# A change to a kernel

A Trainium2 kernel in Tile for eight cores. Each change is traced through the code before it is run; then its result is given, and at the end why.

## The inputs

From the reference program:

~~~python
D_MODEL = 1024
BATCH = 1
SEQ = 1024
DEPTH = 1
N_MIXERS = 2
FNET_GROUPS = 8
FNET_GROUP_DIM = D_MODEL // FNET_GROUPS
DIFF_HEADS = 8
DK = D_MODEL // (2 * DIFF_HEADS)
DV = 2 * DK
QK_WIDTH = DIFF_HEADS * 2 * DK
V_WIDTH = DIFF_HEADS * DV
Q_BLOCK = 128
ALIBI_MAX_BIAS = 8.0
D_FF = 2816
CONV_WIDTH = 3
LN_EPS = 1e-5
ALPHA = (2.0 * DEPTH) ** 0.25
BETA = (8.0 * DEPTH) ** -0.25
kernel_name = "hybrid_fnet_diffattn_encoder"
_drawn_inputs = setup_float32
def setup_float32(seed: int = 0) -> dict:
    key = jax.random.key(0)
    keys = iter(jax.random.split(key, 64))
    def nrm(shape, scale):
        return jax.random.normal(next(keys), shape, jnp.float32) * scale
    def gain(n):
        return 1.0 + nrm((n,), 0.02)
    d = {}
    d["x"] = nrm((BATCH, SEQ, D_MODEL), 1.0)
    d["c"] = nrm((BATCH, D_MODEL), 1.0)
    def ada(prefix):
        d[prefix + "ada_w"] = nrm((D_MODEL, 6 * D_MODEL), 0.5 * D_MODEL ** -0.5)
        d[prefix + "ada_b"] = nrm((6 * D_MODEL,), 0.01)
    def ln(name):
        d[name + "_g"] = gain(D_MODEL)
        d[name + "_b"] = nrm((D_MODEL,), 0.01)
    def ffn(prefix):
        d[prefix + "ffn_w_up"] = nrm((D_MODEL, 2 * D_FF), BETA * D_MODEL ** -0.5)
        d[prefix + "ffn_conv_w"] = nrm((CONV_WIDTH, 2 * D_FF), CONV_WIDTH ** -0.5)
        d[prefix + "ffn_conv_b"] = nrm((2 * D_FF,), 0.01)
        d[prefix + "ffn_w_down"] = nrm((D_FF, D_MODEL), BETA * D_FF ** -0.5)
    ada("l0_")
    d["l0_fnet_w_out"] = nrm((D_MODEL, D_MODEL), BETA * D_MODEL ** -0.5)
    ln("l0_ln_mix")
    ffn("l0_")
    ln("l0_ln_ffn")
    ada("l1_")
    w_qk = nrm((D_MODEL, 2 * QK_WIDTH), D_MODEL ** -0.5)
    w_v = nrm((D_MODEL, V_WIDTH), BETA * D_MODEL ** -0.5)
    d["l1_attn_w_in"] = jnp.concatenate([w_qk, w_v], axis=1)
    d["l1_attn_lambda_q1"] = nrm((DK,), 0.1)
    d["l1_attn_lambda_k1"] = nrm((DK,), 0.1)
    d["l1_attn_lambda_q2"] = nrm((DK,), 0.1)
    d["l1_attn_lambda_k2"] = nrm((DK,), 0.1)
    d["l1_attn_subln_g"] = gain(DV)
    d["l1_attn_w_out"] = nrm((V_WIDTH, D_MODEL), BETA * V_WIDTH ** -0.5)
    ln("l1_ln_mix")
    ffn("l1_")
    ln("l1_ln_ffn")
    return d
def setup_float32(seed=0):
    import zlib
    import numpy as np
    out = dict(_drawn_inputs(seed))
    spreads = {}
    factors = {'l0_ada_b': 8.0,
     'l0_ln_mix_g': 7.338,
     'l0_ln_mix_b': 14.852,
     'l0_ffn_conv_b': 64.0,
     'l0_ln_ffn_g': 8.004,
     'l0_ln_ffn_b': 16.336,
     'l0_ffn_w_up': 3.813,
     'l0_ffn_conv_w': 3.782,
     'l0_ffn_w_down': 3.751}
    for name, (base, spread) in spreads.items():
        noise = np.random.default_rng([zlib.crc32(name.encode()), seed]).standard_normal(out[name].shape)
        drawn = base * np.exp(spread * noise) if base else spread * noise
        out[name] = __import__('jax').numpy.asarray(drawn.astype(out[name].dtype))
    for name, factor in factors.items():
        out[name] = (out[name] * factor).astype(out[name].dtype)
    return out
def setup_inputs():
    return {k: jnp.asarray(v).astype(jnp.bfloat16) for k, v in setup_float32(0).items()}
~~~

## The kernel

This version passes the check below.

~~~python
import math
import numpy as np
import ml_dtypes
import concourse.bass as bass
from concourse import mybir
from concourse.libnrt import (
    TRN2_NUM_CORES_PER_NODE,
    PhysicalAddress,
    get_dma_mask_from_physical,
    logical_to_physical_core_id,
)
BF = mybir.dt.bfloat16
F32 = mybir.dt.float32
AF = mybir.ActivationFunctionType
OP = mybir.AluOpType
MESH = ("core_a", "core_b", "hbm")
G8 = [list(range(8))]
D = 1024
FF = 2816
FS = FF // 8
CH = [(0, 128), (128, 128)]
EPS = 1e-5
ALPHA = 2.0 ** 0.25
def input_shard_spec():
    return {"x": (None, MESH, None), "l0_ada_b": (None,)}
def _tables():
    s = np.arange(256)[:, None]
    m = np.arange(128)[None, :]
    ang = lambda k: 2 * np.pi * ((s * k) % 1024) / 1024
    blocks = []
    for r in (1, 3, 0, 2):
        c, sn = np.cos(ang(4 * m + r)), np.sin(ang(4 * m + r))
        if r == 0:
            sn[:, 0] = np.cos(ang(np.array([[512]])))[:, 0]
        blocks += [c, sn]
    seq = np.stack(blocks, axis=1).reshape(2, 128, 8, 128).transpose(1, 0, 2, 3)
    d = np.arange(128)
    a2 = 2 * np.pi * ((d[:, None] * d[None, :]) % 128) / 128
    norm = 1.0 / math.sqrt(1024 * 128)
    ch = np.concatenate([np.cos(a2) * norm, -np.sin(a2) * norm, np.sin(a2) * norm, np.eye(128)], axis=1)
    bf = ml_dtypes.bfloat16
    return np.ascontiguousarray(seq).astype(bf), ch.astype(bf)
def kernel(tc, ins, outs):
    nc = tc.nc
    seq_np, ch_np = _tables()
    seq_d = nc.inline_tensor(seq_np, name="dft_seq")
    ch_d = nc.inline_tensor(ch_np, name="dft_ch")
    NOSYNC = mybir.DependencyInfo(mybir.DependencyClass.NoSync, mybir.DependencyReason.DATA)
    SYNC = mybir.DependencyInfo(mybir.DependencyClass.Sync, mybir.DependencyReason.DATA)
    ET = mybir.EngineType
    with tc.sbuf_pool(name="sb", bufs=1) as p, tc.psum_pool(name="ps", bufs=1) as pp:
        T = lambda shape, dt, name, tag=None: p.tile(shape, dt, name=name, tag=tag or name)
        P = lambda shape, bank, name, dt=F32: pp.tile(shape, dt, name=name, tag=name, offset=bank * 2048)
        last = [None]
        after = [None]
        def load(out, in_):
            i = nc.sync.dma_start(out=out, in_=in_).ins
            if last[0] is not None:
                tc.add_manual_dep(i, last[0].name, NOSYNC, reason="load order")
            if after[0] is not None:
                tc.add_manual_dep(i, after[0].name, SYNC, reason="load start")
                after[0] = None
            last[0] = i
            return i
        hx = T([128, 8, 128], BF, "hx")
        fr = T([128, 8, 128], BF, "fr")
        ma = [T([128, 8, 3], F32, f"ma{i}") for i in range(2)]
        hall = [[T([128, 8, n, 64], BF, f"hall{a}{j}") for j, n in enumerate((2, 2, 4))] for a in range(2)]
        gr = [T([128, 8, 128], BF, f"gr{t}") for t in range(2)] + [T([128, 6, 128], BF, "gr2")]
        al = T([128, 4, 8, 256], BF, "al")
        def main(cc):
            sems = iter(cc.sems)
            def send(out, src, pattern, kind, **sizes):
                s = next(sems)
                inc = cc.remote_dma_broadcast_einops(out, src, remote_sem=s, **{kind: pattern}, sizes=sizes or None)
                return lambda: cc.wait_inc(s, inc, acquire=[out])
            A2A = ("R p S f -> S p R f", "rearrange")
            AG = ("R p f -> S p R f", "repeat")
            x = T([128, D], BF, "x")
            for h in range(2):
                nc.scalar.dma_start(out=x[:, h * 512:(h + 1) * 512], in_=ins["x"][0, :, h * 512:(h + 1) * 512])
            c8 = T([8, 128], BF, "c8")
            nc.scalar.dma_start(out=c8[:], in_=ins["c"][0].rearrange("(k p) -> k p", p=128))
            chm = T([128, 512], BF, "chm")
            nc.scalar.dma_start(out=chm[:], in_=ch_d[:, :])
            cd, ident = chm[:, 0:128], chm[:, 384:512]
            seq = T([128, 2, 8, 128], BF, "seq")
            eps_t = T([128, 2], F32, "eps_t")
            nc.vector.memset(eps_t[:, 0:1], EPS)
            nc.vector.memset(eps_t[:, 1:2], EPS / (ALPHA * ALPHA))
            warm = T([128, 2], F32, "warm")
            nc.scalar.activation(out=warm[:, 0:1], in_=eps_t[:, 0:1], func=AF.Sqrt)
            pid = nc.sync.partition_id()
            vpid = nc.vector.partition_id()
            ada = ins["l0_ada_w"].rearrange("(k p) n -> p k n", p=128)
            adb = ins["l0_ada_b"]
            aw = {}
            ab = [T([128, 3], BF, f"ab{i}") for i in range(2)]
            def load_ada(i, between=None):
                aw[i] = T([128, 8, 384], BF, f"aw{i}", tag="aw")
                for h in range(2):
                    if h and between:
                        load_gm(between)
                    load(aw[i][:, 4 * h:4 * h + 4], ada[:, 4 * h:4 * h + 4, bass.ds(pid * 384 + i * 3072, 384)])
                load(ab[i][:], adb[bass.ds(pid * 384 + i * 3072, 384)].rearrange("(q p) -> p q", p=128))
            load_ada(0)
            load(seq[:, :, 0:2], seq_d[:, :, 0:2])
            dz = T([128, 512], BF, "dz")
            nc.vector.memset(dz[:], 0.0)
            def spin(n, bank, rhs=None):
                if n == 0:
                    return
                t = P([128, 512], bank, f"spin{len(spins)}")
                spins.append(t)
                for _ in range(n):
                    nc.tensor.matmul(t[:], dz[:, 0:128], dz[:] if rhs is None else rhs, start=True, stop=True)
            spins = []
            spin(11, 7)
            st = T([128, 2, 6], F32, "st0")
            for h in range(2):
                nc.vector.bn_stats(out=st[:, h, :], in_=x[:, h * 512:(h + 1) * 512])
            mv0 = T([128, 2], F32, "mv0")
            rs0 = T([128, 1], F32, "rs0")
            nc.vector.bn_aggr(out=mv0[:], in_=st[:])
            nc.scalar.activation(out=rs0[:], in_=mv0[:, 1:2], func=AF.Sqrt, bias=eps_t[:, 0:1])
            nc.vector.reciprocal(out=rs0[:], in_=rs0[:])
            hn = T([128, D], BF, "hn")
            hn_i = nc.vector.tensor_scalar(out=hn[:], in0=x[:], scalar1=mv0[:, 0:1], scalar2=rs0[:], op0=OP.subtract, op1=OP.mult).ins
            wait_hx = send(hx[:], hn[:].rearrange("p (s f) -> p s f", s=8), *A2A)
            s8 = T([8, 128], BF, "s8")
            nc.scalar.activation(out=s8[:], in_=c8[:], func=AF.Silu)
            cps = P([128, 8], 6, "cps", BF)
            nc.tensor.transpose(cps[:], s8[:], chm[0:8, 384:392])
            cs = T([128, 8], BF, "cs")
            nc.scalar.copy(out=cs[:], in_=cps[:])
            nc.scalar.activation(out=warm[:, 0:1], in_=eps_t[:, 0:1], func=AF.Sqrt)
            rotf = T([128, 256], F32, "rotf")
            nc.scalar.copy(out=rotf[:, 0:128], in_=ident)
            nc.scalar.copy(out=rotf[:, 128:256], in_=ident)
            rot = lambda lanes: rotf[:, lanes:lanes + 128]
            after[0] = hn_i
            load(seq[:, :, 2:4], seq_d[:, :, 2:4])
            load(seq[:, :, 4:8], seq_d[:, :, 4:8])
            wo = T([128, 8, D], BF, "wo")
            wod = ins["l0_fnet_w_out"].rearrange("(g p) n -> p g n", p=128)
            def load_wo(*parts):
                for g, h0, *h1 in parts:
                    c = slice(512 * h0, 512 * (h1[0] if h1 else h0 + 1))
                    load(wo[:, g, c], wod[:, g, c])
            load_wo((0, 0, 2), (1, 0))
            def ada_matmuls(i, bank):
                mps = P([128, 3], bank, f"mps{i}")
                for q in range(3):
                    for k in range(8):
                        nc.tensor.matmul(mps[:, q:q + 1], aw[i][:, k, q * 128:(q + 1) * 128], cs[:, k:k + 1], start=(k == 0), stop=(i == 0 and k == 7))
                    if i:
                        nc.tensor.matmul(mps[:, q:q + 1], ident, ab[i][:, q:q + 1], start=False, stop=True)
                return mps
            def ada_vectors(i, mps):
                mo = T([128, 3], F32, f"mo{i}")
                if i:
                    mo_i = nc.scalar.copy(out=mo[:], in_=mps[:]).ins
                else:
                    mo_i = nc.vector.tensor_tensor(out=mo[:], in0=mps[:], in1=ab[i][:], op=OP.add).ins
                return ma[i][:].rearrange("p r q -> p (r q)"), send(ma[i][:], mo[:], *AG), mo_i
            mps = ada_matmuls(0, 7)
            spin(2, 6)
            wait_hx()
            he = T([128, 4, 128], BF, "he")
            ho = T([128, 4, 128], BF, "ho")
            nb = T([128, 2, 128], BF, "nb")
            hee = T([128, 2, 128], BF, "hee")
            heo = T([128, 2, 128], BF, "heo")
            nc.vector.tensor_tensor(out=ho[:], in0=hx[:, 0:4], in1=hx[:, 4:8], op=OP.subtract)
            nc.vector.tensor_tensor(out=nb[:], in0=hx[:, 6:8], in1=hx[:, 2:4], op=OP.subtract)
            ma1, wait_ma1, mo_i = ada_vectors(0, mps)
            after[0] = mo_i
            load_wo((1, 1), (2, 0, 2), (3, 0, 2), (4, 0, 2), (5, 0))
            nc.vector.tensor_tensor(out=he[:], in0=hx[:, 0:4], in1=hx[:, 4:8], op=OP.add)
            nc.vector.tensor_tensor(out=hee[:], in0=he[:, 0:2], in1=he[:, 2:4], op=OP.add)
            nc.vector.tensor_tensor(out=heo[:], in0=he[:, 0:2], in1=he[:, 2:4], op=OP.subtract)
            a_, b_ = ho[:, 0:2], ho[:, 2:4]
            Pt = T([128, 514], BF, "Pt")
            Qt = T([128, 514], BF, "Qt")
            nc.gpsimd.memset(Qt[:, 0:514:512], 0.0)
            C1, S1, C3, S3, C0, S0, C2, S2 = range(8)
            plans = [
                ("po", 0, [[(a_, C1), (nb, S1)], [(a_, C3), (b_, S3)]]),
                ("qo", 1, [[(a_, S1), (b_, C1)], [(a_, S3), (nb, C3)]]),
                ("ee", 2, [[(hee, C0)], [(hee, S0)]]),
                ("eo", 3, [[(heo, C2)], [(heo, S2)]]),
            ]
            sc1 = T([128, 1], F32, "sc1")
            shv = T([128, 1], BF, "shv")
            chs = T([128, 384], BF, "chs")
            for nm, bank, groups in plans:
                ps = P([128, 2, 128], bank, nm)
                for q, terms in enumerate(groups):
                    mm = [(src, tb, i) for src, tb in terms for i in range(2)]
                    for n, (src, tb, i) in enumerate(mm):
                        nc.tensor.matmul(ps[:, q, :], src[:, i, :], seq[:, i, tb, :], start=(n == 0), stop=(n == len(mm) - 1))
                t4 = lambda t: t[:, 0:512].rearrange("p (m q) -> p q m", q=4)
                if nm == "po":
                    nc.scalar.copy(out=t4(Pt)[:, 1::2, :], in_=ps[:])
                elif nm == "qo":
                    nc.vector.tensor_copy(out=t4(Qt)[:, 1::2, :], in_=ps[:])
                elif nm == "ee":
                    nc.vector.tensor_copy(out=Pt[:, 0:512:4], in_=ps[:, 0, :])
                    nc.vector.tensor_copy(out=Pt[:, 512:513], in_=ps[:, 1, 0:1])
                    nc.vector.tensor_copy(out=Qt[:, 4:512:4], in_=ps[:, 1, 1:128])
                else:
                    nc.scalar.copy(out=Pt[:, 2:512:4], in_=ps[:, 0, :])
                    nc.scalar.copy(out=Qt[:, 2:512:4], in_=ps[:, 1, :])
            wait_ma1()
            nc.vector.tensor_scalar(out=sc1[:], in0=ma1[:, bass.ds(vpid + 8, 1)], scalar1=1.0, scalar2=None, op0=OP.add)
            nc.vector.tensor_scalar(out=shv[:], in0=ma1[:, bass.ds(vpid, 1)], scalar1=1024.0, scalar2=None, op0=OP.mult)
            nc.vector.tensor_scalar(out=chs[:], in0=chm[:, 0:384], scalar1=sc1[:], scalar2=None, op0=OP.mult)
            fT = T([128, D], BF, "fT")
            fq = [P([128, 256], bank, f"fq{j}") for j, bank in enumerate((4, 6, 5, 7))]
            cols = (slice(0, 256), slice(256, 512), slice(512, 256, -1), slice(256, 0, -1))
            for j, sl in enumerate(cols):
                nc.tensor.matmul(fq[j][:], chs[:, 0:128], Pt[:, sl], start=True, stop=False)
                if j == 0:
                    nc.tensor.matmul(fq[0][:, 0:1], cd, shv[:], start=False, stop=False)
            for j, sl in enumerate(cols):
                nc.tensor.matmul(fq[j][:], chs[:, 128:256] if j < 2 else chs[:, 256:384], Qt[:, sl], start=False, stop=True)
            for j in range(4):
                o = fT[:, 256 * j:256 * j + 256]
                if j % 2:
                    nc.scalar.copy(out=o, in_=fq[j][:])
                else:
                    ft_i = nc.vector.tensor_copy(out=o, in_=fq[j][:]).ins
            wait_fr = send(fr[:], fT[:].rearrange("p (s f) -> p s f", s=8), *A2A)
            def gate_columns(i, col):
                gc = T([128, 8], BF, f"gc{i}")
                nc.vector.tensor_scalar(out=gc[:], in0=col, scalar1=1.0 / ALPHA, scalar2=None, op0=OP.mult)
                return gc
            def gate_rows(i, gc, bank, parts):
                w, l = D // parts, 128 // parts
                ps = P([128, w], bank, f"gps{i}")
                for c in range(w // 128):
                    for h in range(parts):
                        k = h * (w // 128) + c
                        nc.tensor.matmul(ps[h * l:(h + 1) * l, c * 128:(c + 1) * 128], gc[:, k:k + 1].to_broadcast([128, l]), ident, start=True, stop=True)
                return ps
            gps = gate_rows(0, gate_columns(0, ma1[:, 16:24]), 6, 2)
            g1b = T([128, 512], BF, "g1b")
            nc.scalar.copy(out=g1b[:], in_=gps[:])
            spin(5, 0)
            xh = T([128, 2, 512], BF, "xh")
            gm = {nm: T([128, w], BF, nm) for nm, w in (("mix_g", 512), ("mix_b", 512), ("ffn_g", 256), ("ffn_b", 256))}
            def load_gm(nm):
                w = gm[nm].shape[1]
                l = w // 8
                load(gm[nm][:], ins["l0_ln_" + nm].rearrange("(h w) -> h w", w=w)[:, None, :].to_broadcast([D // w, l, w]))
            after[0] = ft_i
            load_wo((5, 1), (6, 0, 2), (7, 0, 2))
            for h in range(2):
                load(xh[h * 64:h * 64 + 64], ins["x"][0].rearrange("(a q) d -> q a d", q=64)[:, :, h * 512:(h + 1) * 512])
            load_ada(1, "mix_g")
            load_gm("mix_b")
            cv = T([4, 2, FS], BF, "cv")
            load(cv[0:3], ins["l0_ffn_conv_w"].rearrange("w (h f) -> w h f", h=2)[:, :, bass.ds(pid * FS, FS)])
            load(cv[3:4], ins["l0_ffn_conv_b"][None, :].rearrange("w (h f) -> w h f", h=2)[:, :, bass.ds(pid * FS, FS)])
            wu = T([128, 8, 2, FS], BF, "wu")
            wud = ins["l0_ffn_w_up"].rearrange("(k p) (h n) -> p k h n", p=128, h=2)
            KO = [0, 4, 1, 5, 2, 6, 3, 7]
            def load_wu(ks):
                for k in ks:
                    load(wu[:, k], wud[:, k, :, bass.ds(pid * FS, FS)])
            load_wu(KO[:3])
            same = T([128, 128], F32, "same")
            lane = T([128, 4, 6], F32, "lane")
            nc.vector.tensor_tensor(out=same[:], in0=rot(0), in1=rot(32), op=OP.add)
            nc.vector.tensor_tensor(out=same[:], in0=same[:], in1=rot(64), op=OP.add)
            nc.vector.tensor_tensor(out=same[:], in0=same[:], in1=rot(96), op=OP.add)
            nc.vector.memset(lane[:], 0.0)
            for j in range(4):
                nc.vector.memset(lane[32 * j:32 * j + 32, j, :], 1.0)
            wait_fr()
            yp = [P([128, 512], 4 + a, f"yp{a}") for a in range(2)]
            for a, gs in ((0, range(7)), (1, range(2)), (0, (7,)), (1, range(2, 8))):
                for g in gs:
                    for h in range(2):
                        nc.tensor.matmul(yp[a][h * 64:h * 64 + 64, :], fr[:, g, a * 64:a * 64 + 64], wo[:, g, h * 512:(h + 1) * 512], start=(g == 0), stop=(g == 7))
            ma2 = None
            sc2 = T([128, 8], F32, "sc2")
            cwf = T([128, 7, 4], F32, "cwf")
            h2 = [T([128, 8, 64], BF, f"h2{a}") for a in range(2)]
            x1 = [T([128, 512], BF, f"x1{a}") for a in range(2)]
            wait_h = [[None] * 3, [None] * 3]
            h2_i = [None, None]
            def front(a):
                bank = (6, 5)[a]
                tile = lambda nm, w=512, dt=BF: T([128, w], dt, f"{nm}a{a}")
                y, z, m, xn = (tile("res_" + c) for c in "yzmn")
                def means(nm, src, which):
                    s6, mv, rs = (tile(nm + c, w, F32) for c, w in (("s6", 6), ("mv", 2), ("rs", 1)))
                    sp = P([128, 2, 6], bank, f"{nm}sp{a}")
                    nc.vector.bn_stats(out=s6[:], in_=src)
                    yield
                    for h in range(2):
                        nc.tensor.matmul(sp[:, h, :], rot(64 * h), s6[:], start=True, stop=True)
                    yield
                    nc.vector.bn_aggr(out=mv[:], in_=sp[:])
                    nc.scalar.activation(out=rs[:], in_=mv[:, 1:2], func=AF.Sqrt, bias=eps_t[:, which:which + 1])
                    yield mv[:, 0:1], rs[:]
                if a:
                    yc = tile("res_c")
                    nc.scalar.copy(out=yc[:], in_=yp[a][:])
                    yield "c"
                    nc.vector.tensor_tensor(out=y[:], in0=yc[:], in1=g1b[:], op=OP.mult)
                else:
                    nc.vector.tensor_tensor(out=y[:], in0=yp[a][:], in1=g1b[:], op=OP.mult)
                yield "y"
                (nc.gpsimd if a else nc.vector).tensor_tensor(out=z[:], in0=y[:], in1=xh[:, a, :], op=OP.add)
                yield "z"
                for l, mr in zip("bsa", means("mz", z[:], 1)):
                    yield l
                mu, rs = mr
                nc.vector.scalar_tensor_tensor(out=m[:], in0=z[:], scalar=mu, in1=gm["mix_g"][:], op0=OP.subtract, op1=OP.mult)
                yield "m"
                nc.vector.reciprocal(out=rs, in_=rs)
                yield "r"
                nc.vector.scalar_tensor_tensor(out=x1[a][:], in0=m[:], scalar=rs, in1=gm["mix_b"][:], op0=OP.mult, op1=OP.add)
                yield "x"
                for l, mr in zip("BSA", means("mx", x1[a][:], 0)):
                    yield l
                mu, rs = mr
                nc.vector.reciprocal(out=rs, in_=rs)
                nc.vector.tensor_scalar(out=xn[:], in0=x1[a][:], scalar1=mu, scalar2=rs, op0=OP.subtract, op1=OP.mult)
                yield "N"
                tp = [P([128, 2, 128], (7, 3 + 2 * a)[e], f"tp{a}{e}", BF) for e in range(2)]
                for c in range(4):
                    nc.tensor.transpose(tp[c % 2][:, c // 2, :], xn[:, c * 128:(c + 1) * 128], ident)
                yield "T"
                for c in range(4):
                    for h in range(2):
                        k = c + 4 * h
                        src, dst = tp[c % 2][:, c // 2, h * 64:h * 64 + 64], h2[a][:, 2 * c + h, :]
                        if c % 2:
                            i = nc.scalar.activation(out=dst, in_=src, func=AF.Identity, scale=sc2[:, k:k + 1], bias=ma2[:, k:k + 1])
                        else:
                            i = nc.vector.tensor_scalar(out=dst, in0=src, scalar1=sc2[:, k:k + 1], scalar2=ma2[:, k:k + 1], op0=OP.mult, op1=OP.add)
                h2_i[a] = i.ins
                for j, (c, n) in enumerate(((0, 2), (2, 2), (4, 4))):
                    wait_h[a][j] = send(hall[a][j][:].rearrange("p r c q -> p r (c q)"), h2[a][:, c:c + n].rearrange("p c q -> p (c q)"), *AG)
                yield "H"
            def h_rows(a, k):
                c, h = k % 4, k // 4
                return hall[a][min(c, 2)][:, :, h + (2 if c == 3 else 0), :]
            us = {}
            x1p = [P([128, 2, 256], bank, f"x1p{a}") for a, bank in ((0, 6), (1, 4))]
            def quarter_rows(a):
                for b in range(2):
                    for j in range(4):
                        lane0 = 64 * (j // 2) + 32 * b
                        nc.tensor.matmul(x1p[a][32 * j:32 * j + 32, b, :], ident[:, lane0:lane0 + 32], x1[a][:, (j % 2) * 256:(j % 2) * 256 + 256], start=True, stop=True)
            def conv_columns():
                cwp = P([128, 7, 4], 4, "cwp", BF)
                for hf in range(2):
                    for c in range(2):
                        nc.tensor.transpose(cwp[:, hf * 3 + c, :], cv[:, hf, c * 128:c * 128 + 128], chm[0:4, 384:388])
                    for b in range(2):
                        nc.tensor.transpose(cwp[64 * b:64 * b + 64, hf * 3 + 2, :], cv[:, hf, 256:320], chm[0:4, 384:388])
                        l = 64 * (1 - hf) + 32 * b
                        nc.tensor.transpose(cwp[l:l + 32, 6, :], cv[:, hf, 320:352], chm[0:4, 384:388])
                return cwp
            edge = [T([128, 2, 10], BF, f"edge{i}") for i in range(3)]
            for e in edge:
                nc.vector.memset(e[:], 0.0)
            BLOCKS = {(0, 1): [(0, 8, 0)], (0, 0): [(0, 8, 2)], (1, 1): [(0, 4, 0), (4, 4, 1)], (1, 0): [(0, 4, 2), (4, 2, 3), (6, 2, 7)]}
            def open_up(t):
                for hf in (1, 0):
                    us[t, hf] = [P([128, n, 2, 64], bank, f"u{t}{hf}{r}") for r, n, bank in BLOCKS[t, hf]]
            def up(t, hf, part, r0, n, a, k):
                o = CH[t][0]
                b0 = r0 - BLOCKS[t, hf][part][0]
                nc.tensor.matmul(us[t, hf][part][:, b0:b0 + n, a, :], wu[:, k, hf, o:o + 128], h_rows(a, k)[:, r0:r0 + n], start=(a == 0 and k == 0), stop=(a == 1 and k == 7))
            FIRST = [(k, hf) for k in KO for hf in (1, 0)]
            def up_first(steps):
                for k, hf in steps:
                    for h in range(2):
                        up(0, hf, 0, 4 * h, 4, 0, k)
            ups = 0
            fronts = [front(0), front(1)]
            for word in ("0yzb 1c 1y 0s spin3 1z 0am ada1 mo1 0r 0x 0B spin4 0S 1b 1s spin2 0A 1a 0N 0T spin5 mod2 0H 1m gate2 copies 1r 1x 1B up up 1S up up up 1A 1N up up 1T 1H quarters").split():
                if word == "ada1":
                    mps = ada_matmuls(1, 1)
                elif word == "mo1":
                    ma2, wait_ma2, mo1_i = ada_vectors(1, mps)
                    after[0] = mo1_i
                    load_wu(KO[3:])
                elif word == "mod2":
                    wait_ma2()
                    nc.vector.tensor_scalar(out=sc2[:], in0=ma2[:, 8:16], scalar1=1.0, scalar2=None, op0=OP.add)
                    gc2 = gate_columns(1, ma2[:, 16:24])
                elif word == "gate2":
                    gps = gate_rows(1, gc2, 6, 4)
                    cwp = conv_columns()
                elif word == "copies":
                    g2b = T([128, 256], BF, "g2b")
                    nc.scalar.copy(out=g2b[:], in_=gps[:])
                    nc.scalar.copy(out=cwf[:], in_=cwp[:])
                elif word == "quarters":
                    quarter_rows(1)
                    quarter_rows(0)
                elif word == "up":
                    if not us:
                        open_up(0)
                        wait_h[0][0]()
                    elif ups in (4, 8):
                        wait_h[0][ups // 4]()
                    up_first(FIRST[ups:ups + 1])
                    ups += 1
                elif word[:4] == "spin":
                    spin(int(word[4:]), 0)
                else:
                    for l in word[1:]:
                        assert next(fronts[int(word[0])]) == l
            tc.keep_in_program_order(nc.gpsimd.memset(al[:], 0.0))
            nc.scalar.activation(out=warm[:, 1:2], in_=eps_t[:, 0:1], func=AF.Gelu)
            after[0] = h2_i[1]
            wd = T([128, 2, 8, D], BF, "wd")
            wd2 = T([128, 6, D], BF, "wd2")
            wds = ins["l0_ffn_w_down"].rearrange("(r f) n -> f r n", r=8)
            for t, (o, n) in enumerate(CH[:2]):
                for r in range(0, 8, 2):
                    load(wd[:, t, r:r + 2], wds[o:o + n, r:r + 2])
            wdr = ins["l0_ffn_w_down"].rearrange("(r g f) n -> r f g n", r=8, f=16)
            for r in range(8):
                load(wd2[16 * r:16 * r + 16], wdr[r][:, 16:22])
            load_gm("ffn_g")
            load_gm("ffn_b")
            x1q = T([128, 2, 2, 256], BF, "x1q")
            wait_g = {}
            up_first(FIRST[ups:8])
            wait_h[0][2]()
            up_first(FIRST[8:])
            for hf in (1, 0):
                for j, ks in enumerate((KO[:2], KO[2:4], KO[4:])):
                    if hf:
                        wait_h[1][j]()
                    for k in ks:
                        for h in range(2):
                            up(0, hf, 0, 4 * h, 4, 1, k)
            for a in range(2):
                nc.vector.tensor_copy(out=x1q[:, a], in_=x1p[a][:])
            A2A_G = "R (i f) S q -> S (R f) i q", "rearrange"
            f_, v_, gl_, ga_ = {}, {}, {}, {}
            def conv(t, hf):
                us_ = [u[:].rearrange("p r a q -> p (r a q)") for u in us[t, hf]]
                ff = T([128, D], F32, f"f{t}{hf}", tag=f"f{hf}" if t == 0 else f"f1{hf}")
                vv = v_[t, hf] = T([128, D], BF, f"v{t}{hf}", tag=f"v{t}{hf}")
                w = lambda i: cwf[:, hf * 3 + t, i:i + 1]
                def stt(out, u, i, add):
                    nc.vector.scalar_tensor_tensor(out=out, in0=u, scalar=w(i), in1=add, op0=OP.mult, op1=OP.add)
                c0 = 0
                for h, u in enumerate(us_):
                    m = u.shape[1]
                    c1 = c0 + m
                    nc.scalar.activation(out=ff[:, c0:c1], in_=u, func=AF.Identity, scale=w(1), bias=w(3))
                    yield
                    stt(ff[:, c0 + 1:c1], u[:, 0:m - 1], 0, ff[:, c0 + 1:c1])
                    if h:
                        before = us_[h - 1]
                        stt(ff[:, c0:c0 + 1], before[:, before.shape[1] - 1:], 0, ff[:, c0:c0 + 1])
                        stt(vv[:, c0 - 1:c0], u[:, 0:1], 2, ff[:, c0 - 1:c0])
                    stt(vv[:, c0:c1 - 1], u[:, 1:m], 2, ff[:, c0:c1 - 1])
                    c0 = c1
                    yield
                nc.vector.tensor_copy(out=vv[:, D - 1:D], in_=ff[:, D - 1:D])
                yield
            half = lambda nm, tag, dt=BF: T([128, D], dt, nm, tag=tag)[:, 0:512].rearrange("p (r q) -> p r q", q=64)
            ALL = slice(0, 8)
            uz, uy1, uy0 = (P([128, 8, 64], 4 + i, "u" + nm) for i, nm in enumerate(("z", "y1", "y0")))
            es01, es2 = P([128, 2, 2, 8], 7, "es01"), P([128, 2, 8], 3, "es2")
            es = [es01[:, 0], es01[:, 1], es2[:]]
            def up_rest(u, hf, a, l, o, n, k):
                nc.tensor.matmul(u[l:l + n], wu[:, k, hf, o:o + n], h_rows(a, k), start=(k == 0), stop=(k == 7))
            def edge_conv(x, u, ci, swap, nm, f, vtag):
                w = lambda i: cwf[:, ci, i:i + 1]
                e = edge[x]
                ef = e[:].rearrange("p a b -> p (a b)")
                nc.scalar.copy(out=e[:, :, 0:8], in_=u[:, :, 0:64:63].rearrange("p r q -> p q r"))
                nc.scalar.activation(out=f, in_=u[:], func=AF.Identity, scale=w(1), bias=w(3))
                yield
                for l in range(0, 128, swap):
                    a = (l // swap) % 2
                    src = l + swap - 2 * swap * a
                    mv = ef[:, a:a + 18].rearrange("p (x y) -> p x y", y=9)[:, :, 0:8]
                    nc.tensor.matmul(es[x][l:l + swap], ident[:, src:src + swap], mv, start=True, stop=True)
                yield
                v = half("v" + nm, vtag)
                stt = lambda out, u, i, add: nc.vector.scalar_tensor_tensor(out=out, in0=u, scalar=w(i), in1=add, op0=OP.mult, op1=OP.add)
                stt(f[:, :, 1:64], u[:, :, 0:63], 0, f[:, :, 1:64])
                yield v
                stt(f[:, :, 0], es[x][:, 1], 0, f[:, :, 0])
                stt(v[:, :, 0:63], u[:, :, 1:64], 2, f[:, :, 0:63])
                stt(v[:, :, 63], es[x][:, 0], 2, f[:, :, 63])
                yield
            for hf in (1, 0):
                for _ in conv(0, hf):
                    pass
            for k in KO:
                for hf in range(2):
                    for a in range(2):
                        up_rest(uz, hf, a, 64 * (1 - hf) + 32 * a, 320, 32, k)
            fzy = T([128, D], F32, "fzy0", tag="f1")[:].rearrange("p (x r q) -> p x r q", x=2, q=64)
            cz = edge_conv(0, uz, 6, 32, "z", fzy[:, 0], "v11")
            cy1 = edge_conv(1, uy1, 5, 64, "y1", half("fy1", "f0", F32), "v10")
            cy0 = edge_conv(2, uy0, 2, 64, "y0", fzy[:, 1], "v01")
            def up_y(u, hf):
                for k in KO:
                    for a in range(2):
                        up_rest(u, hf, a, 64 * a, 256, 64, k)
            next(cz)
            up_y(uy1, 1)
            next(cz)
            vz = next(cz)
            next(cz)
            gl0 = T([128, D], BF, "glu0", tag="gl0")
            ga0 = T([128, D], BF, "ga0")
            nc.scalar.activation(out=gl0[:], in_=v_[0, 1][:], func=AF.Gelu)
            nc.gpsimd.tensor_tensor(out=ga0[:], in0=gl0[:], in1=v_[0, 0][:], op=OP.mult)
            wait_g[0] = send(gr[0][:], ga0[:].rearrange("p (s f) -> p s f", s=8), *A2A)
            next(cy1)
            up_y(uy0, 0)
            next(cy1)
            vy1 = next(cy1)
            next(cy1)
            next(cy0)
            glz, gly = half("glz", "gl1"), half("gly", "gl0")
            nc.scalar.activation(out=glz[64:128], in_=vz[0:64], func=AF.Gelu)
            nc.scalar.activation(out=gly, in_=vy1, func=AF.Gelu)
            open_up(1)
            def up_one(hf, part, ks):
                r0, n, _ = BLOCKS[1, hf][part]
                for k in ks:
                    for a in range(2):
                        up(1, hf, part, r0, n, a, k)
            up_one(1, 0, KO[:4])
            next(cy0)
            vy0 = next(cy0)
            next(cy0)
            up_one(1, 0, KO[4:])
            up_one(1, 1, KO)
            for part in range(3):
                up_one(0, part, KO)
            c11 = conv(1, 1)
            next(c11)
            gaz = T([128, 8, 64], BF, "gaz")
            gay = T([128, 8, 64], BF, "gay")
            nc.gpsimd.tensor_tensor(out=gaz[64:128], in0=glz[64:128], in1=vz[64:128], op=OP.mult)
            nc.gpsimd.tensor_tensor(out=gay[:], in0=gly, in1=vy0, op=OP.mult)
            wait_z = [send(gr[2][:, 4:6, 64 * a:64 * a + 64], gaz[64 + 32 * a:96 + 32 * a], *A2A_G, f=16) for a in range(2)]
            wait_z += [send(gr[2][:, 0:4, 64 * a:64 * a + 64], gay[64 * a:64 * a + 64], *A2A_G, f=16) for a in range(2)]
            wait_g[2] = lambda: [w() for w in wait_z]
            c10 = conv(1, 0)
            next(c11)
            next(c11)
            next(c10)
            for _ in c11:
                pass
            gl1 = T([128, D], BF, "glu1", tag="gl1")
            ga1 = T([128, D], BF, "ga1")
            nc.scalar.activation(out=gl1[:], in_=v_[1, 1][:], func=AF.Gelu)
            next(c10)
            next(c10)
            nc.gpsimd.tensor_tensor(out=ga1[:, 0:510], in0=gl1[:, 0:510], in1=v_[1, 0][:, 0:510], op=OP.mult)
            next(c10)
            next(c10)
            nc.vector.tensor_tensor(out=ga1[:, 510:766], in0=gl1[:, 510:766], in1=v_[1, 0][:, 510:766], op=OP.mult)
            next(c10)
            next(c10)
            nc.vector.tensor_tensor(out=ga1[:, 766:D], in0=gl1[:, 766:D], in1=v_[1, 0][:, 766:D], op=OP.mult)
            wait_g[1] = send(gr[1][:], ga1[:].rearrange("p (s f) -> p s f", s=8), *A2A)
            nc.scalar.activation(out=warm[:, 0:1], in_=eps_t[:, 0:1], func=AF.Sqrt)
            y2 = [P([128, 256], 4 + i, f"y2{i}") for i in range(4)]
            def down(i, t):
                for r in range(8 if t < 2 else 6):
                    w = wd[:, t, r] if t < 2 else wd2[:, r]
                    for j in range(4):
                        nc.tensor.matmul(y2[i][32 * j:32 * j + 32, :], gr[t][:, r, 32 * i:32 * i + 32], w[:, 256 * j:256 * j + 256], start=(t == 0 and r == 0), stop=(t == 1 and r == 7))
            fin = T([128, 4, 256], BF, "fin")
            def back_chain(i):
                t = f"b{i}"
                y, z, m = (T([128, 256], BF, f"res_{c}b{i}") for c in "yzm")
                s6, s24 = T([128, 6], F32, "s6" + t), T([128, 4, 6], F32, "s24" + t)
                sp = P([128, 4, 6], i, "sp" + t)
                mv, rs = T([128, 2], F32, "mv" + t), T([128, 1], F32, "rs" + t)
                flat = lambda x: x[:].rearrange("p a b -> p (a b)")
                nc.vector.tensor_tensor(out=y[:], in0=y2[i][:], in1=g2b[:], op=OP.mult)
                yield
                nc.vector.tensor_tensor(out=z[:], in0=y[:], in1=x1q[:, i // 2, i % 2], op=OP.add)
                yield
                nc.vector.bn_stats(out=s6[:], in_=z[:])
                yield
                nc.vector.tensor_tensor(out=s24[:], in0=s6[:, None, :].to_broadcast([128, 4, 6]), in1=lane[:], op=OP.mult)
                yield
                nc.tensor.matmul(flat(sp), same[:], flat(s24), start=True, stop=True)
                yield
                nc.vector.bn_aggr(out=mv[:], in_=sp[:])
                nc.scalar.activation(out=rs[:], in_=mv[:, 1:2], func=AF.Sqrt, bias=eps_t[:, 1:2])
                yield
                nc.vector.scalar_tensor_tensor(out=m[:], in0=z[:], scalar=mv[:, 0:1], in1=gm["ffn_g"][:], op0=OP.subtract, op1=OP.mult)
                yield
                nc.vector.reciprocal(out=rs[:], in_=rs[:])
                yield
                nc.vector.scalar_tensor_tensor(out=fin[:, i], in0=m[:], scalar=rs[:], in1=gm["ffn_b"][:], op0=OP.mult, op1=OP.add)
                yield
            back = [back_chain(i) for i in range(4)]
            wait_g[0]()
            wait_g[2]()
            for i in range(2):
                down(i, 0)
                down(i, 2)
            down(2, 0)
            wait_g[1]()
            for piece in ((0, 1), (1, 1), (2, 2), "00000", (2, 1), "1101011", (3, 0), (3, 2), (3, 1), "002121121223232323323333"):
                if isinstance(piece, tuple):
                    down(*piece)
                else:
                    for i in piece:
                        next(back[int(i)], None)
            return fin
        shared = [hx, fr, *ma, *hall[0], *hall[1], *gr]
        with tc.manual_schedule(engines={ET.PE, ET.DVE, ET.Activation}):
            with tc.collective(replica_groups=G8, shared_outs=[s[:] for s in shared], sems=16) as cc:
                fin = main(cc)
        NODE = TRN2_NUM_CORES_PER_NODE
        with tc.collective(replica_groups=G8, shared_outs=[al[:]], sems=4) as cc:
            for i in range(4):
                for arm in tc.SwitchCoreId([ET.Pool], n=4 * NODE):
                    rank = arm.logical % 8
                    base = arm.logical % NODE - rank
                    phys = [logical_to_physical_core_id(base + r, arm.node_id_4, trn_type="TRN2") for r in range(8)]
                    assert phys[rank] == arm.pa.phys
                    mask = [get_dma_mask_from_physical(q, phys[0]) for q in phys]
                    pa = PhysicalAddress.from_phys(phys[0])
                    cc.remote_dma(al[:, i, rank, :], fin[:, i, :], remote_sem=cc.sems[i], pid=pa.pnc, routing_id=pa.rid, dma_engine_mask=mask[rank])
                    if not rank:
                        cc.wait_inc(cc.sems[i], sum(bin(m).count("1") for m in mask), acquire=[al[:, i]])
        ov = outs[0][0].rearrange("(r i q) (j c) -> i j q r c", i=4, q=32, j=4)
        for i in range(4):
            for j in range(4):
                lanes = slice(32 * j, 32 * j + 32)
                nc.sync.dma_start(out=ov[i][j], in_=al[lanes, i])
~~~

## The check

Each version is built for the chip and then run in the instruction-level simulator with its race detector on. The run must end, and the outputs must be finite and agree with the reference within bounds. A version can fail by a data race, a semaphore race, a deadlock, NaN or inf, wrong values, a read of memory that it has not written, or a refusal by the build. The simulator fills memory that was never written with NaN and refuses most reads of bytes that still belong to an earlier tile. Tile gives a tile its slot at its first write; tiles of one tag take their slots in the order in which the code first writes them, while other ready work may be reordered; a deadlock over slots is found when the kernel is built. The race detector takes semaphore waits and drains, with what follows from them, as order. Queue order serves between TensorE's matmuls and transposes, except in the row-tile case below; on another engine it does not order a compute instruction's write after an earlier compute instruction's read, whatever the distance. It also counts as data races, when nothing orders them, two engines on one PSUM bank and 32-partition quadrant, reads included; two matmuls from different row tiles of one tiling mode into one bank and quadrant; and two Pool instructions in which different Q7 cores both read or both write the same 16 partitions, the cores being counted from each operand's start partition. A wait on an engine's compute instruction covers its earlier compute instructions. Most reads of SBUF or PSUM bytes last written under another tensor's name are refused, padding included.

## Change 1, to the kernel above

~~~diff
--- before.py
+++ after.py
@@ -369,7 +369,7 @@
             edge = [T([128, 2, 10], BF, f"edge{i}") for i in range(3)]
             for e in edge:
                 nc.vector.memset(e[:], 0.0)
-            BLOCKS = {(0, 1): [(0, 8, 0)], (0, 0): [(0, 8, 2)], (1, 1): [(0, 4, 0), (4, 4, 1)], (1, 0): [(0, 4, 2), (4, 2, 3), (6, 2, 7)]}
+            BLOCKS = {(0, 1): [(0, 8, 0)], (0, 0): [(0, 8, 2)], (1, 1): [(0, 4, 0), (4, 4, 1)], (1, 0): [(0, 2, 2), (2, 2, 3), (4, 2, 7), (6, 2, 6)]}
             def open_up(t):
                 for hf in (1, 0):
                     us[t, hf] = [P([128, n, 2, 64], bank, f"u{t}{hf}{r}") for r, n, bank in BLOCKS[t, hf]]
@@ -384,7 +384,7 @@
                         up(0, hf, 0, 4 * h, 4, 0, k)
             ups = 0
             fronts = [front(0), front(1)]
-            for word in ("0yzb 1c 1y 0s spin3 1z 0am ada1 mo1 0r 0x 0B spin4 0S 1b 1s spin2 0A 1a 0N 0T spin5 mod2 0H 1m gate2 copies 1r 1x 1B up up 1S up up up 1A 1N up up 1T 1H quarters").split():
+            for word in ("0yzb 1c 1y 0s spin4 1z 0am ada1 mo1 0r 0x 0B conv spin2 0S 1b 1s spin2 0A 1a 0N 0T spin5 mod2 0H 1m gate2 spin3 1r 1x 1B up up up 1S up up up 1A 1N 1T up up 1H quarters").split():
                 if word == "ada1":
                     mps = ada_matmuls(1, 1)
                 elif word == "mo1":
@@ -397,11 +397,10 @@
                     gc2 = gate_columns(1, ma2[:, 16:24])
                 elif word == "gate2":
                     gps = gate_rows(1, gc2, 6, 4)
-                    cwp = conv_columns()
-                elif word == "copies":
                     g2b = T([128, 256], BF, "g2b")
                     nc.scalar.copy(out=g2b[:], in_=gps[:])
-                    nc.scalar.copy(out=cwf[:], in_=cwp[:])
+                elif word == "conv":
+                    nc.scalar.copy(out=cwf[:], in_=conv_columns()[:])
                 elif word == "quarters":
                     quarter_rows(1)
                     quarter_rows(0)
@@ -545,7 +544,7 @@
             next(cy0)
             up_one(1, 0, KO[4:])
             up_one(1, 1, KO)
-            for part in range(3):
+            for part in range(4):
                 up_one(0, part, KO)
             c11 = conv(1, 1)
             next(c11)
@@ -562,6 +561,8 @@
             next(c10)
             for _ in c11:
                 pass
+            next(c10)
+            next(c10)
             gl1 = T([128, D], BF, "glu1", tag="gl1")
             ga1 = T([128, D], BF, "ga1")
             nc.scalar.activation(out=gl1[:], in_=v_[1, 1][:], func=AF.Gelu)
@@ -570,15 +571,15 @@
             nc.gpsimd.tensor_tensor(out=ga1[:, 0:510], in0=gl1[:, 0:510], in1=v_[1, 0][:, 0:510], op=OP.mult)
             next(c10)
             next(c10)
-            nc.vector.tensor_tensor(out=ga1[:, 510:766], in0=gl1[:, 510:766], in1=v_[1, 0][:, 510:766], op=OP.mult)
-            next(c10)
-            next(c10)
+            nc.gpsimd.tensor_tensor(out=ga1[:, 510:766], in0=gl1[:, 510:766], in1=v_[1, 0][:, 510:766], op=OP.mult)
+            for _ in c10:
+                pass
             nc.vector.tensor_tensor(out=ga1[:, 766:D], in0=gl1[:, 766:D], in1=v_[1, 0][:, 766:D], op=OP.mult)
             wait_g[1] = send(gr[1][:], ga1[:].rearrange("p (s f) -> p s f", s=8), *A2A)
             nc.scalar.activation(out=warm[:, 0:1], in_=eps_t[:, 0:1], func=AF.Sqrt)
             y2 = [P([128, 256], 4 + i, f"y2{i}") for i in range(4)]
-            def down(i, t):
-                for r in range(8 if t < 2 else 6):
+            def down(i, t, *rows):
+                for r in range(*rows or (8 if t < 2 else 6,)):
                     w = wd[:, t, r] if t < 2 else wd2[:, r]
                     for j in range(4):
                         nc.tensor.matmul(y2[i][32 * j:32 * j + 32, :], gr[t][:, r, 32 * i:32 * i + 32], w[:, 256 * j:256 * j + 256], start=(t == 0 and r == 0), stop=(t == 1 and r == 7))
@@ -617,7 +618,7 @@
                 down(i, 2)
             down(2, 0)
             wait_g[1]()
-            for piece in ((0, 1), (1, 1), (2, 2), "00000", (2, 1), "1101011", (3, 0), (3, 2), (3, 1), "002121121223232323323333"):
+            for piece in ((0, 1), (1, 1), (2, 2), "00000", (2, 1), "1101011", (3, 0), (3, 2), "0021211221", (3, 1, 0, 4), "2", (3, 1, 4, 8), "2223333323333"):
                 if isinstance(piece, tuple):
                     down(*piece)
                 else:
~~~

### Trace

1. The hunks, in order.
   - `BLOCKS[1, 0]` becomes four two-row blocks in PSUM banks 2, 3, 7 and 6; the new tile is `u103` in bank 6.
   - The word list changes: `conv` comes early, `copies` goes, the spins are recounted, there is one more `up`, and `1T` precedes two `up`s.
   - The `g2b` copy joins `gate2`. The `cwf` copy and `conv_columns()` (`cwp`, bank 4) move into `conv`.
   - `range(3)` becomes `range(4)` for `up_one(0, part, KO)`.
   - Two `next(c10)` are added before `gl1`.
   - `ga1[:, 510:766]` moves from Vector to Pool, and the last `next(c10)` pair becomes a full drain of the generator.
   - `down` takes an optional row range, and the final piece list is re-cut.

2. Block shapes. `P([128, n, 2, 64])` with n = 2 is 256 fp32, 1024 bytes, inside one bank. The parts start at rows 0, 2, 4, 6 and each has `b0` = 0. For part 3, `h_rows(a, k)[:, 6:8]` has N = 128. `start` is true only at a = 0, k = 0, the first entry of `KO`. It clears the bits of the whole bank; a = 1 writes other columns, finds clear bits and overwrites, as the Trainium skill's PSUM page says. `stop` falls at k = 7, a = 1, the last trip. Rows 0 to 7 are all covered, and `range(4)` matches four parts.

3. Does `u103` meet another live tile in bank 6? The earlier tiles there are `gps1`, `x1p0` and `uy0`. `x1p0` is read by the `x1q` copies before the `uz` work. `uy0` is read by `cy0`: the Scalar copies in its first step, then `stt` reads up to its fourth `next(cy0)`. That fourth step stands before `up_one(1, 0, KO[4:])`, so before all four parts of `up_one(0, ...)`. Tile makes the Tensor write wait for those reads. Of Tensor, `cy0` itself needs only work that is earlier there, the matmuls into `uy0` and `es2` included, so no cycle arises. The later tile `y22` is first written at `down(2, 0)`; it must wait for the last `c10` read of `u103`, which is earlier in program order and needs no later matmul. Closed.

4. Banks 2, 3 and 7 for the other parts. Bank 3 held `es2` and bank 7 `es01`; both are last read in the fourth steps of `cy0`, `cz` and `cy1`, all before the writes. Bank 2 held `u000`, consumed by `conv(0, 0)`. Closed.

5. Does each `ga1` slice read finished columns? `conv(1, 0)` now has four blocks of 256 and nine yields: ACT and stt per block, then the tail.
   - Yield 1 is the `next(c10)` kept before the `c11` drain: ACT of block 0.
   - The two added calls: stt of block 0 (v columns 0 to 254), ACT of block 1.
   - The kept pair after `gl1`: stt of block 1, giving column 255 by the boundary line and 256 to 510, then ACT of block 2. Pool reads 0 to 509.
   - Next pair: stt of block 2, giving 511 and 512 to 766, then ACT of block 3. Pool reads 510 to 765.
   - The drain: stt of block 3, giving 767 and 768 to 1022, then the tail at 1023. Vector reads 766 to 1023.
   Every read column is already written under `v10`.

6. The boundary lines for h = 2 and 3. `before = us_[h - 1]` is the preceding tile, and `before.shape[1]` is 256, so its last column is 255. `ff[:, c0 - 1:c0]` had its tap 0 added in the preceding stt step. Tap 2 then takes `u[:, 0:1]`. The arithmetic is the same as at the earlier joints.

7. Is the new Pool multiply legal and ordered? Its operands `gl1`, `v10` and `ga1` are SBUF bf16, so Pool may touch them. Its neighbour is the Pool multiply on columns 0:510. Both start at partition 0, so each Q7 core keeps its own 16 partitions. Vector's later v writes begin at 767, outside the Pool read, and the last `ga1` slice is disjoint. The send reads all of `ga1`, and Tile tracks both writers.

8. Tags. `v10` was last used by `vy1`, whose reader is the `gly` Gelu, earlier on Scalar; the stt of block 0 now precedes the `gl1` Gelu but depends only on that earlier one. The slot of `gl1` was `glz`, read by the earlier Pool `gaz` multiply. Neither wait points forward.

9. The moved `conv`. `cwp` is in bank 4, before it `yp0`. Its only reader is the `y` product in `0yzb`, earlier. `x1p1`, the next tile in bank 4, is first written at `quarters`. The transposes wait for the `cv` loads. Those sit in the load chain after `mix_b` and before `wu`; they depend on `ft_i` and on the `aw` slot freed by `ada_matmuls(0, 7)`, not on anything after `conv`. All transposes start at input partition 0, so no two differ in row tile. `cwf` is first read in `conv(0, 1)`, far later. No cycle.

10. `gate2` and the spins. `gps1` in bank 6 follows the `mz` and `mx` statistics of front 0, read by `0A`. The Scalar copy to `g2b` now follows at once, and `back_chain` still sees the name. `spin3` after `gate2` makes a new tile in bank 0, written only by Tensor; `u010` follows in the same queue.

11. The `up` count. Three, three and two make eight. At `ups` = 4 `wait_h[0][1]` runs before k = 1 and 5; `FIRST[4:8]` are just those. `ups` = 8 is never seen inside the loop, so is a wait lost? `FIRST[8:8]` is empty, then `wait_h[0][2]()` is called explicitly before `FIRST[8:]`. Each wait is called once. `1T` writes banks 7 and 5, after `0H` has read bank 7, and needs only `1N`. Letters per front keep their sequence: 1 has c y z b s a m r x B S A N T H.

12. `down`: `range(*rows or (8 if t < 2 else 6,))` parses as `range(*(rows or (n,)))`. With (0, 4) and (4, 8) it runs rows 0 to 7 once, with `stop` at 7. Chain steps: chain 0 has 5 + 2 + 2 = 9, chain 1 has 5 + 4 = 9, chain 2 has 4 + 1 + 4 = 9, chain 3 has 5 + 4 = 9; nine yields each.

13. Chain 2 starts before `down(3, 1)`. `y22` is complete after `(2, 2)` and `(2, 1)`. Vector reads bank 6 while Tensor fills bank 7. The matmul of chain 2 between the two halves writes bank 2, so the open group of `y23` keeps its bits. Chain 3 first reads `y23` after `(3, 1, 4, 8)`.

14. Weighing: the riskiest new access is the write of `u103` into bank 6 between `uy0` and `y22`; the fourth `next(cy0)` before `up_one(1, 0, KO[4:])`, with the `c10` drain before `down`, closes it. The Pool read of 510:766 is closed by the stt of block 2. No fault was found, so a pass is forecast.

Verdict before the run: it passes the check (chance of passing: 90 in 100).

### Result

The version passed the check.

## Why change 1 passed

A near version read memory that it had not written, or went out of bounds:

~~~text
concourse.bass_interp.WorkerFailure: Worker process crashed during simulation: 1 (exit code 1), 6 (exit code 1), 7 (exit code 1), 8 (exit code 1)
Worker 1 raised RuntimeError: Attempt to read data for sbuf tensor fin_963 (id: 119) accessed memory that's uninitialized
(The other workers' errors are in this exception's `raised`, and on stderr.)
~~~

From that version to this one:

~~~diff
--- before.py
+++ after.py
@@ -619,5 +619,5 @@
             down(2, 0)
             wait_g[1]()
-            for piece in ((0, 1), (1, 1), (2, 2), "00000", (2, 1), "1101011", (3, 0), (3, 2), "0021211221", (3, 1, 0, 4), "2", (3, 1, 4, 8), "222333323333"):
+            for piece in ((0, 1), (1, 1), (2, 2), "00000", (2, 1), "1101011", (3, 0), (3, 2), "0021211221", (3, 1, 0, 4), "2", (3, 1, 4, 8), "2223333323333"):
                 if isinstance(piece, tuple):
                     down(*piece)
~~~

The easiest place to break is the re-cut piece list. `back_chain` yields nine times and writes `fin[:, i]` only before the ninth yield, so each digit must occur at least nine times over all strings. Nothing in the loop checks that a chain reaches its end: a step too few goes unreported there, and the default in `next(back[int(i)], None)` only silences a step too many.

Here chain 0 has 5 + 2 + 2 and chain 1 has 5 + 4. Chain 2 has 4 + 1 + 4 and chain 3 has 5 + 4, both in the last string "2223333323333" except chain 2's first five. All are nine.

The near version ends with "222333323333", which differs by one `3`. Its chain 3 gets 4 + 4 = 8 steps and stops after the reciprocal, so `fin[:, 3]` is never written. The final `cc.remote_dma(al[:, i, rank, :], fin[:, i, :], ...)` reads that slice at i = 3, which fits the message's uninitialized read of `fin_963`; the message names the tensor, not the slice. The rule, that never-written memory may as a rule not be read, is from the check.

The other risk is the fourth block in bank 6. The last `next(cy0)` before `up_one(1, 0, KO[4:])` places the reads of `uy0` ahead of its writes, and the `c10` drain places its reads ahead of `down(2, 0)`.

On a chip. No chip run of this version is shown, and a pass in the simulator leaves that open.

The trace in hindsight. The forecast was right. Step 12 decided it: nine steps for every chain, recounted as 5 + 2 + 2, 5 + 4, 4 + 1 + 4 and 5 + 4. Step 5's slice limits (510, 766 and 1023) also recount correctly.

Steps 1, 3 and 14 call the new tile `u103`. The name is built from the starting row in f"u{t}{hf}{r}", so it is `u106`; the bank, the lifetime and the conclusion are unaffected. Step 3 also gives only the last three earlier tiles of bank 6: `cps`, a spin tile, `fq1`, `gps0` and front 0's statistics come before them, and those that are read are read before `gps1` is written, so nothing changes.

The pass settles, for the simulator, the doubts about bank 6, the early `conv` and the Pool slice.

To carry over. When a string of digits that steps generators is re-cut, count each digit against the generator's yields, because nothing in the loop reports a missing step (`next(..., None)` hides only a surplus one) and the last step here is the one that writes the result.
